# A change to a kernel

A Trainium2 kernel in raw Bass. Each change is traced through the code before it is run; then its result is given, and at the end why.

## The inputs

From the reference program:

~~~python
D_MODEL = 1024
BATCH = 1
SEQ = 1024
DEPTH = 1
DEC_BATCH = 1
DEC_SEQ = 32
PAST_LEN = 256
CHUNK = 64
HEAD_DIM = 64
A_HEADS = D_MODEL // (2 * HEAD_DIM)
A_KV_HEADS = max(1, A_HEADS // 4)
WINDOW = 128
A_PREV_CHUNKS = -(-WINDOW // CHUNK)
A_ROWS = A_PREV_CHUNKS * CHUNK
B_HEADS = D_MODEL // (2 * HEAD_DIM)
B_PREV_CHUNKS = 8
B_ROWS = B_PREV_CHUNKS * CHUNK
REL_CLIP = 128
ROT_DIM = HEAD_DIM // 4
ROPE_THETA = 500000.0
N_GROUPS = 4
EXPERTS_PER_GROUP = 8
TOP_K = 2
EXPERT_FF = D_MODEL // 4
RMS_EPS = 1e-6
MASK_VALUE = -1e30
A_Q = A_HEADS * HEAD_DIM
A_KV = A_KV_HEADS * HEAD_DIM
B_W = B_HEADS * HEAD_DIM
IN_SPLITS = (A_Q, A_Q + A_KV, A_Q + 2 * A_KV, A_Q + 2 * A_KV + B_W, A_Q + 2 * A_KV + 2 * B_W)
IN_WIDTH = A_Q + 2 * A_KV + 3 * B_W
MIX_WIDTH = A_Q + B_W
kernel_name = 'hymba_swa_sink_chunkband_hmoe_step'
~~~

The reference program's inputs, by name, type and shape:

~~~text
x_prompt: float32 [1, 1024, 1024]
x_sample: float32 [1, 32, 1024]
cache_a_k: float32 [1, 1, 128, 2, 64]
cache_a_v: float32 [1, 1, 128, 2, 64]
cache_b_k: float32 [1, 1, 256, 8, 64]
cache_b_v: float32 [1, 1, 256, 8, 64]
norm1: float32 [1, 1024]
w_in: float32 [1, 1024, 2304]
q_norm_a: float32 [1, 64]
k_norm_a: float32 [1, 64]
q_norm_b: float32 [1, 64]
k_norm_b: float32 [1, 64]
sinks_a: float32 [1, 8]
rel_bias_b: float32 [1, 8, 257]
out_norm_a: float32 [1, 512]
out_norm_b: float32 [1, 512]
w_out: float32 [1, 1024, 1024]
norm2: float32 [1, 1024]
w_router_group: float32 [1, 1024, 4]
b_router_group: float32 [1, 4]
w_router_expert: float32 [1, 4, 1024, 8]
b_router_expert: float32 [1, 4, 8]
w_gate: float32 [1, 4, 8, 1024, 256]
w_up: float32 [1, 4, 8, 1024, 256]
w_down: float32 [1, 4, 8, 256, 1024]
~~~

## The kernel

This version passes the check below. Parts that the changes do not touch are left out, as marked.

~~~python
import numpy as np
import concourse.bass as bass
from concourse import mybir
from contextlib import ExitStack
F32 = mybir.dt.float32
BF16 = mybir.dt.bfloat16
I32 = mybir.dt.int32
ALU = mybir.AluOpType
ACT = mybir.ActivationFunctionType
AXX = mybir.AxisListType.X
D = 1024
P = 128
KD = D // P
SEQ, DEC = 1024, 32
NT = SEQ // P + 1
ROWS = NT * P
HD = 64
HEADS = 8
CACHE_A, CACHE_B = 128, 256
EPS = 1e-6
NG, NE, FF = 4, 32, 256
NR = NG + NE
NBLOCK = 48
NINFO = NBLOCK + 3
KW = 5 * P
EW = 2 * KD * FF + 2 * D
W_PART = ((0, KD * FF), (KD * FF, 2 * KD * FF), (2 * KD * FF, EW))
FAR = 1 << 20
BIG = 1e30
CHUNK = (512, 256, 512, 512, 512)
Z_BANK = (0, 1, 2, 3, 1)
CHUNK_AT = (0, 4096, 6144, 10240, 14336)
class Chain:
    def __init__(self, eng, sem):
        self.eng, self.sem, self.base, self.k, self.i, self.per = eng, sem, 0, 0, None, 0
    def enter(self, i, per):
        self.i, self.per, self.k, self.base = i, per, 0, self.base + self.k
    def leave(self, times):
        assert self.k == self.per, (self.k, self.per)
        self.base, self.k, self.i = self.base + times * self.per, 0, None
    def link(self, ins):
        ins.then_inc(self.sem, 1)
        self.k += 1
        v = self.base + self.k
        v = v if self.i is None else self.i * self.per + v
        self.eng.wait_ge(self.sem, v)
def tile_keys(t):
    if t == NT - 1:
        return ([(ROWS, CACHE_A), (SEQ, DEC)], [(ROWS, CACHE_B), (SEQ, DEC)])
    a, b = max(0, t - 1), max(0, t - 4)
    return ([(a * P, (t + 1 - a) * P)], [(b * P, (t + 1 - b) * P)])
def build(nc, d, o):
    ctx = ExitStack()
    with ctx:
        def sem(name):
            return ctx.enter_context(nc.semaphore(name))
        arena = ctx.enter_context(nc.sbuf_tensor("arena", [P, 52700], F32))
        ps = ctx.enter_context(nc.psum_tensor("ps", [P, 8 * 512], F32))
        top = [0]
        def place(n, at=None):
            a = top[0] if at is None else at
            if at is None:
                top[0] += n
            assert a + n <= 52700, (a, n)
            return arena[:, a:a + n]
# ... lines 66 to 69 left out
        sinks = place(HEADS)
# ... lines 71 to 75 left out
        negm = place(2 * 16).rearrange("p (b c) -> p b c", b=2)
        mx = place(2)
        psum_e = place(2 * 16).rearrange("p (b c) -> p b c", b=2)
        esink = place(HEADS)
        rden = place(16)
# ... lines 81 to 87 left out
        qt = place(NT * D).rearrange("p (t g c) -> p t g c", t=NT, g=8)
        row = qt.rearrange("p t g c -> p t (g c)")
# ... lines 90 to 92 left out
        KC = ROWS + CACHE_B
        ktb = place(4 * KC).rearrange("p (g c) -> p g c", g=4)
        KCA = ROWS + CACHE_A
        kta = place(KCA)
# ... lines 97 to 129 left out
        def rt(n):
            return place(NT * n).rearrange("p (t c) -> p t c", t=NT)
        gmx, gsum, gp, idx, v1, v2, e12 = (rt(1) for _ in range(7))
        w12 = rt(2)
# ... lines 134 to 153 left out
        dtop = [free_from]
        def dplace(n):
            dtop[0] += n
            return place(n, dtop[0] - n)
        wx = [dplace(EW) for _ in range(4)][::-1]
        assert rtop <= free_from + 2 * EW
        xg = dplace(4 * D).rearrange("p (b c) -> p b c", b=4)
        xgt = dplace(2 * D).rearrange("p (b k c) -> p b k c", b=2, k=KD)
        yb = dplace(4 * D).rearrange("p (b c) -> p b c", b=4)
        sil = dplace(FF).rearrange("p (b c) -> p b c", b=2)
        hd = dplace(FF).rearrange("p (b c) -> p b c", b=2)
        hdt = dplace(FF).rearrange("p (b c) -> p b c", b=2)
        def bank(n, a=0, b=512):
            return ps[:, n * 512 + a:n * 512 + b]
        o_ps = bank(5)
        SCORES_AT = (0, 512)
        h2d = nc.dram_tensor("h2_rows", [ROWS, D], F32).ap()
        s_const = sem("constants_loaded")
        s_win = [sem(f"w_in{c}_loaded") for c in range(5)]
        s_xt = [sem(f"xt{j}_loaded") for j in range(2)]
        s_xr = [sem(f"xrow{j}_loaded") for j in range(2)]
        s_cache = sem("caches_loaded")
        s_mask = sem("masks_loaded")
        s_bload = sem("bias_loaded")
        s_cload = sem("stage_c_weights_loaded")
        s_xc = [sem(f"residual{j}_loaded") for j in range(2)]
        s_rload = sem("routing_constants_loaded")
        s_xg = sem("xt_scaled")
        s_eps = sem("eps_ready")
        s_ss26 = sem("head_squares_summed")
        s_rs26 = sem("head_rstd_ready")
        s_ssx = sem("x_squares_summed")
        s_rsx = sem("x_rstd_ready")
        s_z = sem("z_chunks_made")
        s_zev = sem("z_chunks_copied")
        s_zn = sem("z_normed")
        s_tr = sem("z_transposed")
        s_tea = sem("transposes_copied_by_act")
        s_tev = sem("transposes_copied_by_dve")
        s_qk = sem("scores_made")
        s_sp = sem("scores_biased")
        s_p = sem("probs_ready")
        s_pt = sem("probs_transposed")
        s_ptv = sem("probs_t_copied_by_dve")
        s_pta = sem("probs_t_copied_by_act")
        s_pv = sem("heads_summed")
        s_es = sem("sinks_exp")
        s_nsk = sem("sinks_shifted")
        s_on = sem("mixer_out_divided")
        s_so = sem("mixer_squares_summed")
        s_og = sem("mixer_out_normed")
        s_t1 = sem("mixer_out_transposed")
        s_ota = sem("ot_copied_by_act")
        s_otv = sem("ot_copied_by_dve")
        s_op = sem("out_projected")
# ... lines 209 to 231 left out
        s_x2o = sem("residual_stored")
        s_w = [[sem(f"expert{j}_{part}_loaded") for part in ("half0", "half1", "down")] for j in range(4)]
        s_g = [sem(f"rows_gathered{j}") for j in range(4)]
        s_gi = sem("indices_copied")
# ... lines 236 to 238 left out
        s_xv = sem("rows_t_copied_by_dve")
        s_gu = sem("gate_up_made")
        s_sil = sem("silu_ready")
        s_h = sem("hidden_ready")
        s_ht = sem("hidden_transposed")
        s_hta = sem("hidden_t_copied")
        s_y = sem("expert_out_made")
        s_ya = sem("expert_out_copied_by_act")
        s_yv = sem("expert_out_copied_by_dve")
        s_add = sem("expert_out_added")
        s_kv = sem("states_stored")
        s_dve = sem("dve_own")
        s_act = sem("act_own")
        s_pool = sem("pool_own")
        C_TR, C_H = 5, 3
        units = [(t, m, h) for t in range(NT) for h in range(HEADS) for m in (0, 1)]
        NU = len(units)
        def unit_info(u):
            t, m, h = units[u]
            segs = tile_keys(t)[m]
            tiles, c = [], 0
            for col, n in segs:
                for k in range(0, n, P):
                    tiles.append((c + k, (col + k) // P, min(P, n - k)))
                c += n
            return t, m, h, segs, tiles, c
        def stat_at(m, h):
            return h // 4 * 8 + m * 4 + h % 4
        def first_bias(t, m):
            if t == NT - 1:
                return 0 if m == 0 else 2 * P
            return ((1 - min(t, 1)) if m == 0 else (4 - min(t, 4))) * P
        def pieces(do, u):
            for t in (u // 16 - 2, u // 16 - 1):
                if 0 <= t < NT:
                    do(t, u - 16 * (t + 1))
        block = ctx.enter_context(nc.Block())
        @block.sync
        def _(sp_):
            def load_x(t, j):
                sp_.dma_start(xt[:, j], d["xT"][t]).then_inc(s_xt[j], 16)
                sp_.dma_start(xr[:, j], d["x"][t]).then_inc(s_xr[j], 16)
            load_x(0, 0)
# ... lines 282 to 299 left out
            sp_.wait_ge(s_zev, 5 + 5 * NT)
            sp_.dma_start(o["kb_p"], ktb[:, :, SEQ - 512:SEQ]).then_inc(s_kv, 16)
            sp_.dma_start(o["ka_p"], kta[:, SEQ - P:SEQ]).then_inc(s_kv, 16)
            sp_.dma_start(o["vb_p"], vb[:, 4:8, :]).then_inc(s_kv, 16)
            sp_.dma_start(o["va_p"], va[:, 7, :]).then_inc(s_kv, 16)
            sp_.dma_start(o["kb_s"], ktb[:, :, SEQ:SEQ + DEC]).then_inc(s_kv, 16)
            sp_.dma_start(o["ka_s"], kta[:, SEQ:SEQ + DEC]).then_inc(s_kv, 16)
            sp_.dma_start(o["vb_s"], vb[0:DEC, 8, :]).then_inc(s_kv, 16)
            sp_.dma_start(o["va_s"], va[0:DEC, 8, :]).then_inc(s_kv, 16)
            def store_rows(t):
                sp_.wait_ge(s_x2, 2 * (t + 1))
                sp_.dma_start(o["y"][t * P:(t + 1) * P, :], row[:, t]).then_inc(s_x2o, 16)
                sp_.wait_ge(s_h2, t + 1)
                sp_.dma_start(h2d[t * P:(t + 1) * P, :], h2[:, t % 2]).then_inc(s_h2o[t % 2], 16)
            for t in range(NT):
# ... lines 315 to 317 left out
                if t >= 1:
                    store_rows(t - 1)
            sp_.wait_ge(s_pv, NU)
            sp_.wait_ge(s_kv, 16 * 8)
            for dst, name in ((c_tri32, "tri32"), (c_steps, "steps"), (c_block, "block"), (c_iota, "iota")):
                sp_.dma_start(dst, d[name].partition_broadcast(P)).then_inc(s_rload, 16)
            for dst, name in ((c_valid, "valid"), (c_far, "far"), (c_token, "token"), (tri, "tri"), (ones, "ones")):
                sp_.dma_start(dst, d[name]).then_inc(s_rload, 16)
            sp_.dma_start(c_row, d["row"].partition_broadcast(P)).then_inc(s_rload, 16)
            sp_.dma_start(c_part, d["part"]).then_inc(s_rload, 16)
            store_rows(NT - 1)
            sp_.wait_ge(s_ctl, 1)
            nb = sp_.value_load(ctl[0:1, NINFO:NINFO + 1], min_val=17, max_val=NBLOCK)
            with sp_.Fori(0, NBLOCK // 4) as i:
                for j in range(4):
                    with sp_.If(i * 4 + j < nb):
# ... lines 334 to 338 left out
                        for part, (c0, c1) in enumerate(W_PART):
                            sp_.dma_start(wx[j][:, c0:c1], d["wexp"][bass.ds(e, 1), :, c0:c1].rearrange("a p c -> p (a c)")
                                          ).then_inc(s_w[j][part], 16)
        @block.gpsimd
        def _(pool):
# ... lines 344 to 346 left out
            def scale_x(wait, j):
                pool.wait_ge(s_xt[j], wait)
                nc.gpsimd.tensor_tensor(xt[:, j], xt[:, j], gain, ALU.mult).then_inc(s_xg, 1)
            scale_x(16, 0)
            with pool.Fori(0, 4) as i:
                scale_x(i * 16 + 16, 1)
                scale_x(i * 16 + 32, 0)
            pool.wait_ge(s_pv, NU)
            pool.wait_ge(s_rv, NT)
            pool.wait_ge(s_h2o[0], 16 * 5)
# ... lines 357 to 366 left out
            def gather(b, j):
                chain.link(nc.gpsimd.tensor_copy(gidx[:, j:j + 1], slot_token[:, bass.ds(b, 1)]))
                pool.sem_inc(s_gi, 1)
                pool.indirect_dma_start(
                    out=xg[:, j], out_offset=None, in_=h2d,
                    in_offset=bass.IndirectOffsetOnAxis(ap=gidx[:, j:j + 1], axis=0),
                    bounds_check=row_bound, oob_is_err=False).then_inc(s_g[j], 16)
            for b in range(3):
                gather(b, b)
            with pool.Fori(0, NBLOCK // 4) as i:
                chain.enter(i, 8)
                for j in range(4):
                    b = i * 4 + j
                    with pool.If(b < nb):
# ... lines 381 to 387 left out
                        pool.indirect_dma_start(
                            out=o["y"], out_offset=bass.IndirectOffsetOnAxis(ap=sidx[:, j % 2:j % 2 + 1], axis=0),
                            in_=yb[:, j], in_offset=None, bounds_check=row_bound,
                            oob_is_err=False, compute_op=ALU.add).then_inc(s_add, 16)
            added = pool.value_load(ctl[0:1, NINFO + 1:NINFO + 2], min_val=16, max_val=16 * (NBLOCK + 4))
            pool.wait_ge(s_add, added)
            pool.wait_ge(s_kv, 16 * 8)
        @block.scalar
        def _(act):
            for c in range(5):
                act.dma_start(w_in[:, CHUNK_AT[c]:CHUNK_AT[c] + KD * CHUNK[c]],
                              d["w_in"][:, CHUNK_AT[c]:CHUNK_AT[c] + KD * CHUNK[c]]).then_inc(s_win[c], 16)
                if c == 0:
# ... lines 401 to 403 left out
                    act.dma_start(rope, d["rope"]).then_inc(s_const, 16)
                    act.dma_start(sinks, d["sinks"].partition_broadcast(P)).then_inc(s_const, 16)
                    act.dma_start(rbias, d["rbias"].partition_broadcast(P)).then_inc(s_const, 16)
            act.dma_start(maska, d["maska"]).then_inc(s_mask, 16)
            act.dma_start(maskb, d["maskb"]).then_inc(s_mask, 16)
            act.dma_start(ktb[:, :, ROWS:], d["ckb"]).then_inc(s_cache, 16)
            act.dma_start(kta[:, ROWS:], d["cka"]).then_inc(s_cache, 16)
            act.dma_start(vb[:, NT:, :], d["cvb"]).then_inc(s_cache, 16)
            act.dma_start(va[:, NT, :], d["cva"]).then_inc(s_cache, 16)
# ... lines 413 to 415 left out
            def rstd(out, ms):
                chain.link(nc.scalar.activation(out, ms, ACT.Ln, bias=eps))
                return nc.scalar.activation(out, out, ACT.Exp, scale=-0.5)
# ... lines 419 to 421 left out
            def square_x(wait, sq1, j):
                act.wait_ge(s_xr[j], wait)
                nc.scalar.activation(xr[:, j], xr[:, j], ACT.Square, scale=D ** -0.5,
                                     accum_out=ssx[:, j:j + 1]).then_inc(s_ssx, 5)
                act.wait_ge(s_ssx, sq1)
                rstd(rsx[:, j:j + 1], ssx[:, j:j + 1]).then_inc(s_rsx, 1)
# ... lines 428 to 440 left out
            def heads_rstd(t1):
                act.wait_ge(s_ss26, t1)
                rstd(rs26, ss26).then_inc(s_rs26, 1)
            def transposes_out(t4, tt, col):
                act.wait_ge(s_tr, t4 + C_TR + 1)
                q = qt[:, tt, 0:4, :] if isinstance(tt, int) else qt[:, bass.ds(tt, 1), 0:4, :].rearrange("p a g c -> p (a g) c")
                nc.scalar.activation(q, bank(5).rearrange("p (g c) -> p g c", g=4), ACT.Copy,
                                     scale=HD ** -0.5).then_inc(s_tea, 1)
                act.wait_ge(s_tr, t4 + C_TR + 2)
                nc.scalar.activation(ktb[:, :, bass.ds(col, P)], bank(6).rearrange("p (g c) -> p g c", g=4),
                                     ACT.Copy).then_inc(s_tea, 1)
# ... lines 452 to 463 left out
            def copy_pt(u):
                _, _, _, _, tiles, _ = unit_info(u)
                cut = (len(tiles) + 1) // 2
                act.wait_ge(s_pt, u + 1)
                rest = tiles[cut:]
                if not rest:
                    act.sem_inc(s_pta, 1)
                    return
                if u >= 2:
                    act.wait_ge(s_pv, u - 1)
                c0 = cut * P
                full = [x for x in rest if x[2] == P]
                ins = None
                if full:
                    c1 = c0 + len(full) * P
                    ins = nc.scalar.activation(pt[:, u % 2, c0:c1], bank(4, 0, c1 - c0), ACT.Copy)
                    c0 = c1
                if len(full) < len(rest):
                    n = rest[-1][2]
                    ins = nc.scalar.activation(pt[0:n, u % 2, c0:c0 + P], bank(4, len(full) * P, len(full) * P + P)[0:n],
                                               ACT.Copy)
                ins.then_inc(s_pta, 1)
            def squares_out(t):
                act.wait_ge(s_on, 2 * (t + 1))
                if t >= 1:
                    act.wait_ge(s_og, 2 * t)
                for m in range(2):
                    ins = nc.scalar.activation(junk[:, 512 * m:512 * m + 512], row[:, t, 512 * m:512 * m + 512], ACT.Square,
                                               scale=512 ** -0.5, accum_out=sso[:, m:m + 1])
                chain.link(ins)
                rstd(rso, sso).then_inc(s_so, 1)
            def act_pieces(t, g):
                if g == 6:
                    act.wait_ge(s_t1, 2 * t + 1)
                    nc.scalar.activation(ot[:, 0:4], bank(6).rearrange("p (g c) -> p g c", g=4), ACT.Copy).then_inc(s_ota, 1)
                if g == 15:
                    act.wait_ge(s_x2, 2 * (t + 1))
                    chain.link(nc.scalar.activation(junk, row[:, t], ACT.Square, scale=D ** -0.5, accum_out=ss2))
                    rstd(rs2, ss2).then_inc(s_s2, 1)
                if g == 18:
                    act.wait_ge(s_t2, 2 * t + 1)
                    nc.scalar.activation(h2t[:, 0:4], bank(6).rearrange("p (g c) -> p g c", g=4), ACT.Copy).then_inc(s_h2a, 1)
            for u in range(NU):
                t, m, h, segs, tiles, width = unit_info(u)
                k = u % 16
                if u >= 3:
                    copy_pt(u - 3)
                act.wait_ge(s_sp, u + 1)
                c = stat_at(m, h)
                nc.scalar.activation(sp[:, u % 4, 0:width], sp[:, u % 4, 0:width], ACT.Exp,
                                     bias=negm[:, t % 2, c:c + 1], accum_out=psum_e[:, t % 2, c:c + 1]).then_inc(s_p, 1)
                if k % 8 == 7:
                    half = k // 8
                    act.wait_ge(s_nsk, 2 * t + half + 1)
                    part = esink[:, 4 * half:4 * half + 4]
                    nc.scalar.activation(part, part, ACT.Exp).then_inc(s_es, 1)
                if k == 3 and t >= 1:
                    squares_out(t - 1)
                pieces(act_pieces, u)
            for u in range(NU - 3, NU):
                copy_pt(u)
            squares_out(NT - 1)
            for u in range(NU, NU + 22):
                pieces(act_pieces, u)
            for n, (t0, t1) in enumerate(((0, NT - 1), (NT - 1, NT))):
                act.wait_ge(s_gx, n + 1)
                nc.scalar.activation(gex[:, t0:t1], gex[:, t0:t1], ACT.Exp).then_inc(s_gxe, 1)
                act.wait_ge(s_v12, n + 1)
                nc.scalar.activation(e12[:, t0:t1], e12[:, t0:t1], ACT.Exp).then_inc(s_v12e, 1)
            act.sem_inc(s_ya, 1)
# ... lines 534 to 536 left out
            def rows_t_out(b3, jj):
                act.wait_ge(s_bx, b3)
                nc.scalar.activation(xgt[:, jj, 0:4], bank(2).rearrange("p (g c) -> p g c", g=4), ACT.Copy).then_inc(s_xa, 1)
            def hidden_t_out(made, f):
                act.wait_ge(s_ht, made)
                nc.scalar.activation(hdt[:, f], bank((4, 7)[f], 0, P), ACT.Copy).then_inc(s_hta, 1)
# ... lines 543 to 558 left out
        def _(dve):
# ... lines 560 to 563 left out
            def norm_z(t5, tt, t1, j):
# ... lines 565 to 569 left out
                link(nc.vector.tensor_reduce(ss26, sqh, AXX, ALU.add))
                nc.vector.tensor_scalar(ss26, ss26, 1.0 / HD, None, ALU.mult).then_inc(s_ss26, 1)
                dve.wait_ge(s_rs26, t1)
                link(nc.vector.tensor_tensor(sqh, zh, rs26.unsqueeze(2).broadcast_to([P, 26, HD]), ALU.mult))
# ... lines 574 to 577 left out
                rp = rope[:, tt, :] if isinstance(tt, int) else rope[:, bass.ds(tt, 1), :].rearrange("p a c -> p (a c)")
                cos = rp[:, 0:8].unsqueeze(1).broadcast_to([P, 10, 8])
                sin = rp[:, 8:16].unsqueeze(1).broadcast_to([P, 10, 8])
                x1, x2 = zh[:, 0:10, 0:8], zh[:, 0:10, 8:16]
                tmp = sqh[:, 0:10]
                nc.vector.tensor_tensor(tmp[:, :, 0:8], x1, cos, ALU.mult)
                nc.vector.tensor_tensor(tmp[:, :, 8:16], x2, sin, ALU.mult)
                nc.vector.tensor_tensor(tmp[:, :, 16:24], x2, cos, ALU.mult)
                link(nc.vector.tensor_tensor(tmp[:, :, 24:32], x1, sin, ALU.mult))
                nc.vector.tensor_tensor(x1, tmp[:, :, 0:8], tmp[:, :, 8:16], ALU.subtract)
                nc.vector.tensor_tensor(x2, tmp[:, :, 16:24], tmp[:, :, 24:32], ALU.add).then_inc(s_zn, 1)
            def transposes_out(t4, tt, col):
                dve.wait_ge(s_tr, t4 + C_TR + 3)
                q = qt[:, tt, 4:8, :] if isinstance(tt, int) else qt[:, bass.ds(tt, 1), 4:8, :].rearrange("p a g c -> p (a g) c")
                nc.vector.tensor_scalar(q, bank(7).rearrange("p (g c) -> p g c", g=4), HD ** -0.5, None,
                                        ALU.mult).then_inc(s_tev, 1)
                dve.wait_ge(s_tr, t4 + C_TR + 4)
                nc.vector.tensor_copy(kta[:, bass.ds(col, P)], bank(4, 0, P)).then_inc(s_tev, 1)
            norm_z(0, 0, 1, 0)
            with dve.Fori(0, 4) as i:
# ... lines 598 to 605 left out
            def copy_pt(u):
                _, _, _, _, tiles, _ = unit_info(u)
                cut = (len(tiles) + 1) // 2
                dve.wait_ge(s_pt, u + 1)
                if u >= 2:
                    dve.wait_ge(s_pv, u - 1)
                full = [x for x in tiles[:cut] if x[2] == P]
                assert len(full) == cut
                nc.vector.tensor_copy(pt[:, u % 2, 0:cut * P], bank(3, 0, cut * P)).then_inc(s_ptv, 1)
            def reciprocals(t, half):
                dve.wait_ge(s_p, 16 * t + 8 * (half + 1))
                dve.wait_ge(s_es, 2 * t + half + 1)
                s8 = psum_e[:, t % 2, 8 * half:8 * half + 8]
                r8 = rden[:, 8 * half:8 * half + 8]
                nc.vector.tensor_copy(r8[:, 4:8], s8[:, 4:8])
                link(nc.vector.tensor_tensor(r8[:, 0:4], s8[:, 0:4], esink[:, 4 * half:4 * half + 4], ALU.add))
                link(nc.vector.reciprocal(r8, r8))
            def divide(t, half):
                dve.wait_ge(s_pv, 16 * t + 8 * (half + 1))
                for m in range(2):
                    a, c = 512 * m + 256 * half, 8 * half + 4 * m
                    ins = nc.vector.tensor_tensor(row[:, t, a:a + 256].rearrange("p (h c) -> p h c", c=HD),
                                                  o_ps[:, 256 * m:256 * m + 256].rearrange("p (h c) -> p h c", c=HD),
                                                  rden[:, c:c + 4].unsqueeze(2).broadcast_to([P, 4, HD]), ALU.mult)
                ins.then_inc(s_on, 1)
            def norm_out(t):
                dve.wait_ge(s_so, t + 1)
                if t == 0:
                    dve.wait_ge(s_cload, 16 * 4)
                for m in range(2):
                    part = row[:, t, 512 * m:512 * m + 512]
                    nc.vector.scalar_tensor_tensor(part, part, rso[:, m:m + 1], g_o[:, 512 * m:512 * m + 512],
                                                   ALU.mult, ALU.mult).then_inc(s_og, 1)
            def dve_pieces(t, g):
                if g == 6:
                    dve.wait_ge(s_t1, 2 * t + 2)
                    nc.vector.tensor_copy(ot[:, 4:8], bank(7).rearrange("p (g c) -> p g c", g=4)).then_inc(s_otv, 1)
                if g in (11, 15):
                    n = (g - 11) // 4
                    dve.wait_ge(s_op, 2 * t + n + 1)
                    if n == 0:
                        dve.wait_ge(s_xc[t % 2], 16 * (t // 2 + 1))
                    nc.vector.tensor_tensor(row[:, t, 512 * n:512 * n + 512], bank(6 + n),
                                            xc[:, t % 2, 512 * n:512 * n + 512], ALU.add).then_inc(s_x2, 1)
                if g == 16:
                    dve.wait_ge(s_s2, t + 1)
                    if t >= 2:
                        dve.wait_ge(s_h2o[t % 2], 16 * (t // 2))
                        dve.wait_ge(s_t2, 2 * (t - 1))
                    nc.vector.scalar_tensor_tensor(h2[:, t % 2], row[:, t], rs2, g2, ALU.mult, ALU.mult).then_inc(s_h2, 1)
                if g == 18:
                    dve.wait_ge(s_t2, 2 * t + 2)
                    nc.vector.tensor_copy(h2t[:, 4:8], bank(7).rearrange("p (g c) -> p g c", g=4)).then_inc(s_h2v, 1)
                if g == 20:
                    dve.wait_ge(s_r, t + 1)
                    nc.vector.tensor_copy(lt[0:NR], bank(6, 0, P)[0:NR]).then_inc(s_lt, 1)
                if g == 21:
                    dve.wait_ge(s_lg, t + 1)
                    nc.vector.tensor_tensor(logits[:, t], bank(7, 0, NR), rbias, ALU.add).then_inc(s_rv, 1)
            for u in range(NU):
                t, m, h, segs, tiles, width = unit_info(u)
                k = u % 16
                c = stat_at(m, h)
                if t == 0 and m == 1:
                    if h == 0:
                        dve.wait_ge(s_bload, 16)
                    link(nc.vector.tensor_tensor(bm[:, h], bm[:, h], maskb, ALU.add))
                if u >= 3:
                    copy_pt(u - 3)
                dve.wait_ge(s_qk, u + 1)
                if u >= 4:
                    dve.wait_ge(s_pt, u - 3)
                b0 = first_bias(t, m)
                at = SCORES_AT[m]
                add = bm[:, h, b0:b0 + width] if m else maska[:, b0:b0 + width]
                link(nc.vector.tensor_tensor_reduce(
                    out=sp[:, u % 4, 0:width], in0=ps[:, at:at + width], in1=add, scale=1.0,
                    scalar=sinks[:, h:h + 1] if m == 0 else -3e38, op0=ALU.add, op1=ALU.max,
                    accum_out=mx[:, u % 2:u % 2 + 1]))
                nc.vector.tensor_scalar(negm[:, t % 2, c:c + 1], mx[:, u % 2:u % 2 + 1], -1.0, None,
                                        ALU.mult).then_inc(s_sp, 1)
                if k == 11:
                    divide(t, 0)
                if k == 3 and t >= 1:
                    divide(t - 1, 1)
                if k == 4 and t >= 1:
                    norm_out(t - 1)
                if k % 8 == 7:
                    half = k // 8
                    dve.wait_ge(s_sp, u + 1)
                    nc.vector.tensor_tensor(esink[:, 4 * half:4 * half + 4], sinks[:, 4 * half:4 * half + 4],
                                            negm[:, t % 2, 8 * half:8 * half + 4], ALU.add).then_inc(s_nsk, 1)
                if k == 9:
                    reciprocals(t, 0)
                if k == 1 and t >= 1:
                    reciprocals(t - 1, 1)
                pieces(dve_pieces, u)
            for u in range(NU - 3, NU):
                copy_pt(u)
            reciprocals(NT - 1, 1)
            divide(NT - 1, 1)
            norm_out(NT - 1)
            for u in range(NU, NU + 8):
                pieces(dve_pieces, u)
            dve.wait_ge(s_rload, 16 * 11)
            tt_, ts_, red = nc.vector.tensor_tensor, nc.vector.tensor_scalar, nc.vector.tensor_reduce
            def wide(x, n):
                return x.broadcast_to([P, x.shape[1], n])
            def top_one(values, best, scratch, at, hot, iota, n):
                link(red(best, values, AXX, ALU.max))
                link(tt_(scratch, values, wide(best, n), ALU.is_lt))
                link(ts_(scratch, scratch, 1000.0, None, ALU.mult))
                link(tt_(scratch, scratch, iota, ALU.add))
                link(red(at, scratch, AXX, ALU.min))
                link(tt_(hot, iota, wide(at, n), ALU.is_equal))
            def choose(t0, t1):
                dve.wait_ge(s_rv, t1)
# ... lines 723 to 725 left out
                gl, el = logit[:, :, 0:NG], logit[:, :, NG:NR]
                iota4 = c_iota[:, 0:NG].unsqueeze(1).broadcast_to([P, n, NG])
                iota32 = c_iota.unsqueeze(1).broadcast_to([P, n, NE])
                top_one(gl, gmx_, geq_, idx_, goh_, iota4, NG)
                tt_(gex_, gl, wide(gmx_, NG), ALU.subtract).then_inc(s_gx, 1)
                link(ts_(geq_, goh_, BIG, -BIG, ALU.mult, ALU.add))
                e4 = el.rearrange("p t (g e) -> p t g e", g=NG)
                m4 = m32_.rearrange("p t (g e) -> p t g e", g=NG)
                for g in range(NG):
                    ins = tt_(m4[:, :, g], e4[:, :, g], wide(goh_[:, :, g:g + 1], 8), ALU.mult)
                link(ins)
                for g in range(NG):
                    ins = tt_(m4[:, :, g], m4[:, :, g], wide(geq_[:, :, g:g + 1], 8), ALU.add)
                link(ins)
                top_one(m32_, v1_, eq_, idx_, oh1_, iota32, NE)
# ... lines 741 to 744 left out
                link(tt_(eq_, oh1_, oh2_, ALU.add))
                tt_(mb[:, t0:t1], eq_, wide(c_valid[:, t0:t1].unsqueeze(2), NE), ALU.mult).then_inc(s_mb, 1)
            choose(0, NT - 1)
            for u in range(NU + 8, NU + 22):
# ... lines 749 to 758 left out
            link(ts_(cmpb, incl, c_part, None, ALU.is_le))
            red(bexp, cmpb, AXX, ALU.add).then_inc(s_bx1, 1)
            dve.wait_ge(s_bx2, 1)
            link(ts_(ctlf[0:1, 0:NINFO], ps[0:1, 512:512 + NINFO], NE - 1.0, None, ALU.min))
# ... lines 763 to 785 left out
            for n0, n1 in ((0, NT - 1), (NT - 1, 2 * NT)):
                n = n1 - n0
                def pairs(x, c):
                    return x.rearrange("p t k -> p (t k)")[:, n0:n1].unsqueeze(2).broadcast_to([P, n, c])
# ... lines 790 to 792 left out
                tt_(in_block[:, n0:n1, 0], hot, pairs(c_token, NINFO), ALU.mult)
                tt_(in_block[:, n0:n1, 1], hot, pairs(w12, NINFO), ALU.mult).then_inc(s_in, 1)
            dve.wait_ge(s_tab, 1)
            ts_(slot_token, bank(1, 0, NINFO), float(FAR), None, ALU.add)
# ... lines 797 to 801 left out
            def rows_t_out(b3, jj):
                dve.wait_ge(s_bx, b3)
                nc.vector.tensor_copy(xgt[:, jj, 4:8], bank(3).rearrange("p (g c) -> p g c", g=4)).then_inc(s_xv, 1)
            rows_t_out(3, 0)
            with dve.Fori(0, NBLOCK // 4) as i:
                for j in range(4):
                    b = i * 4 + j
                    with dve.If(b < nb):
                        gate = slot_weight[:, bass.ds(b, 1)]
                        for f in range(2):
                            dve.wait_ge(s_sil, i * 8 + (2 * j + f + 1))
                            nc.vector.scalar_tensor_tensor(hd[:, f], bank(f, P, 2 * P), gate,
                                                           sil[:, f], ALU.mult, ALU.mult).then_inc(s_h, 1)
                        rows_t_out(i * 4 + (j + 4), (j + 1) % 2)
                        dve.wait_ge(s_y, i * 8 + (2 * j + 10))
# ... lines 817 to 819 left out
        def _(pe):
            mm = nc.tensor.matmul
            pe.sem_inc(s_z, 1)
            pe.sem_inc(s_tr, C_TR)
            pe.sem_inc(s_y, 8)
            pe.sem_inc(s_bx, 2)
            def project(t5, t1, j, first=False):
                pe.wait_ge(s_xg, t1)
                for c in range(5):
                    if first:
                        pe.wait_ge(s_win[c], 16)
                    pe.wait_ge(s_zev, t5 + {1: 5, 4: 7}.get(c, c + 1))
                    for k in range(KD):
                        a = CHUNK_AT[c] + k * CHUNK[c]
                        ins = mm(bank(Z_BANK[c], 0, CHUNK[c]), xt[:, j, k, :], w_in[:, a:a + CHUNK[c]],
                                 start=(k == 0), stop=(k == KD - 1))
                    ins.then_inc(s_z, 1)
            def transposes(t2, t1, j):
                pe.wait_ge(s_zn, t1)
                for c0, n, bk, at, freed, v in ((0, 4, 5, 0, s_tea, 1), (1152, 4, 6, 0, s_tea, 2),
                                                (640, 4, 7, 0, s_tev, 1), (512, 1, 4, 0, s_tev, 2)):
                    pe.wait_ge(freed, t2 + v)
                    for g in range(n):
                        ins = nc.tensor.transpose(bank(bk, at + g * P, at + g * P + P), z[:, j, c0 + g * P:c0 + g * P + P], ident)
                    ins.then_inc(s_tr, 1)
            project(0, 1, 0, first=True)
            pe.wait_ge(s_const, 16 * 6)
            with pe.Fori(0, 4) as i:
                for j in range(2):
                    project(i * 10 + 5 * (j + 1), i * 2 + (j + 2), 1 - j)
                    transposes(i * 4 + 2 * j, i * 2 + (j + 1), j)
            transposes(2 * (NT - 1), NT, 0)
            def scores(u):
                if u >= NU:
                    return
                t, m, h, segs, tiles, width = unit_info(u)
                if u >= 2:
                    pe.wait_ge(s_sp, u - 1)
                half, g = (h // 4, h % 4) if m == 0 else (h % 2, 4 + h // 2)
                a = half * HD
                q = qt[a:a + HD, t, g, :]
                kt = kta[a:a + HD] if m == 0 else ktb[a:a + HD, g - 4]
                out0 = SCORES_AT[m]
                c, runs = 0, []
                for col, n in segs:
                    k = 0
                    while k < n:
                        at = out0 + c + k
                        step = min(n - k, 512 - at % 512)
                        runs.append((at, step, col + k))
                        k += step
                    c += n
                for at, step, col in runs:
                    ins = mm(ps[:, at:at + step], q, kt[:, col:col + step], start=True, stop=True)
                ins.then_inc(s_qk, 1)
            def transpose_probs(u):
                t, m, h, segs, tiles, width = unit_info(u)
                pe.wait_ge(s_p, u + 1)
                if u >= 1:
                    pe.wait_ge(s_ptv, u)
                    pe.wait_ge(s_pta, u)
                cut = (len(tiles) + 1) // 2
                for i, (c, _, n) in enumerate(tiles):
                    dst = bank(3, i * P, i * P + P) if i < cut else bank(4, (i - cut) * P, (i - cut) * P + P)
                    ins = nc.tensor.transpose(dst[0:n], sp[:, u % 4, c:c + n], ident)
                ins.then_inc(s_pt, 1)
            def values(u):
                t, m, h, segs, tiles, width = unit_info(u)
                pe.wait_ge(s_ptv, u + 1)
                pe.wait_ge(s_pta, u + 1)
                if u % 8 == 0 and u >= 8:
                    pe.wait_ge(s_on, u // 8)
                at = 256 * m + h % 4 * HD
                for i, (c, vt, n) in enumerate(tiles):
                    v = va[0:n, vt, (h // 4) * HD:(h // 4 + 1) * HD] if m == 0 else vb[0:n, vt, h * HD:(h + 1) * HD]
                    ins = mm(o_ps[:, at:at + HD], pt[0:n, u % 2, i * P:i * P + P], v,
                             start=(i == 0), stop=(i == len(tiles) - 1))
                ins.then_inc(s_pv, 1)
            def pe_pieces(t, g):
                if g == 5:
                    pe.wait_ge(s_og, 2 * (t + 1))
                    if t >= 1:
                        pe.wait_ge(s_lt, t)
                    for c in range(KD):
                        if c == 4 and t >= 1:
                            pe.wait_ge(s_rv, t)
                        ins = nc.tensor.transpose(bank(6 + c // 4, c % 4 * P, c % 4 * P + P), row[:, t, c * P:c * P + P], ident)
                        if c % 4 == 3:
                            ins.then_inc(s_t1, 1)
                if 7 <= g < 15:
# ... lines 910 to 914 left out
                    for c in range(2 * quarter, 2 * quarter + 2):
                        ins = mm(bank(6 + n), ot[:, c], w_out[:, c, 512 * n:512 * n + 512], start=(c == 0), stop=(c == KD - 1))
                    if quarter == 3:
                        ins.then_inc(s_op, 1)
# ... lines 919 to 921 left out
                        ins = nc.tensor.transpose(bank(6 + c // 4, c % 4 * P, c % 4 * P + P), h2[:, t % 2, c * P:c * P + P], ident)
                        if c % 4 == 3:
                            ins.then_inc(s_t2, 1)
                if g == 19:
                    pe.wait_ge(s_h2a, t + 1)
                    pe.wait_ge(s_h2v, t + 1)
                    for c in range(KD):
                        ins = mm(bank(6, 0, P)[0:NR], wr[:, c], h2t[:, c], start=(c == 0), stop=(c == KD - 1))
                    ins.then_inc(s_r, 1)
                if g == 20:
                    pe.wait_ge(s_lt, t + 1)
                    nc.tensor.transpose(bank(7, 0, NR), lt[0:NR], ident[0:NR, 0:NR]).then_inc(s_lg, 1)
            pe.wait_ge(s_cache, 16 * 4)
            scores(0)
            for u in range(NU):
                scores(u + 1)
                if u >= 2:
                    transpose_probs(u - 2)
                if u >= 3:
                    values(u - 3)
                pieces(pe_pieces, u)
            for u in range(NU, NU + 3):
                if u < NU + 2:
                    transpose_probs(u - 2)
                values(u - 3)
            for u in range(NU, NU + 22):
                pieces(pe_pieces, u)
            pe.wait_ge(s_mb, 2)
            pe.wait_ge(s_rv, NT)
            for t in range(NT):
                for s in range(t + 1):
                    mm(ps[:, t * NE:t * NE + NE], tri if s == t else ones, mb[:, s], start=(s == 0), stop=(s == t))
            for s in range(NT):
                ins = mm(ps[:, NT * NE:NT * NE + NE], ones, mb[:, s], start=(s == 0), stop=(s == NT - 1))
            ins.then_inc(s_cum, 1)
            pe.wait_ge(s_bx1, 1)
            mm(ps[0:1, 512:512 + P], bexp, ident, start=True, stop=True).then_inc(s_bx2, 1)
            for n in range(2 * NT):
                if n in (0, NT - 1):
                    pe.wait_ge(s_in, 1 if n == 0 else 2)
                ins = mm(bank(1, 0, 2 * NINFO), in_row[:, n], in_block[:, n].rearrange("p a c -> p (a c)"),
                         start=(n == 0), stop=(n == 2 * NT - 1))
            ins.then_inc(s_tab, 1)
            pe.wait_ge(s_slot, 1)
            nb = pe.value_load(ctl[0:1, NINFO:NINFO + 1], min_val=17, max_val=NBLOCK)
            def rows_t(wait, jj):
                pe.wait_ge(s_g[jj], wait)
                for g in range(8):
                    ins = nc.tensor.transpose(bank(2 + g // 4, g % 4 * P, g % 4 * P + P), xg[:, jj, g * P:g * P + P], ident)
                ins.then_inc(s_bx, 1)
            def hidden_t(made, f):
                pe.wait_ge(s_h, made)
                nc.tensor.transpose(bank((4, 7)[f], 0, P), hd[:, f], ident).then_inc(s_ht, 1)
# ... lines 975 to 1003 left out
INS = ["xT", "x", "w_in", "g1", "ident", "g64", "rope", "sinks", "rbias", "ckb", "cka", "cvb", "cva", "bias", "maskb",
       "maska", "g_o", "w_out", "g2", "wr", "tri32", "steps", "block", "iota", "valid", "far", "token", "row", "part",
       "tri", "ones", "wexp"]
OUTS = {"y": [ROWS, D], "ka_p": [P, P], "va_p": [P, P], "kb_p": [P, 4, 512], "vb_p": [P, 4, 512],
        "ka_s": [P, DEC], "va_s": [DEC, P], "kb_s": [P, 4, DEC], "vb_s": [DEC, 512]}
def kernel(**inputs):
# ... lines 1010 to 1014 left out
    L = {}
# ... lines 1016 to 1072 left out
    for name in INS:
        arr = np.ascontiguousarray(L[name])
        arrays["in_" + name] = arr
        d[name] = nc.dram_tensor("in_" + name, arr.shape, mybir.dt.from_np(arr.dtype), kind="ExternalInput").ap()
    for name, shape in OUTS.items():
        o[name] = nc.dram_tensor("out_" + name, shape, F32, kind="ExternalOutput").ap()
# ... lines 1079 to 1081 left out
    def keys_b(k, n):
        return np.ascontiguousarray(k.transpose(2, 1, 0)).reshape(1, 1, n, 8, HD)
# ... lines 1084 to 1089 left out
~~~

## The check

Each version is built for the chip and then run in the instruction-level simulator with its race detector on. The run must end, and the outputs must be finite and agree with the reference within bounds. A version can fail by a data race, a semaphore race, a deadlock, NaN or inf, wrong values, a read of memory that it has not written, or a refusal by the build. The simulator fills memory that was never written with NaN and refuses most reads of bytes that still belong to an earlier tile. The race detector takes semaphore waits and drains, with what follows from them, as order. Queue order serves between TensorE's matmuls and transposes, except in the row-tile case below; on another engine it does not order a compute instruction's write after an earlier compute instruction's read, whatever the distance. It also counts as data races, when nothing orders them, two engines on one PSUM bank and 32-partition quadrant, reads included; two matmuls from different row tiles of one tiling mode into one bank and quadrant; and two Pool instructions in which different Q7 cores both read or both write the same 16 partitions, the cores being counted from each operand's start partition. A wait on an engine's compute instruction covers its earlier compute instructions. Most reads of SBUF or PSUM bytes last written under another tensor's name are refused, padding included.

## Change 1, to the kernel above

~~~diff
--- before.py
+++ after.py
@@ -166,7 +166,8 @@
         def bank(n, a=0, b=512):
             return ps[:, n * 512 + a:n * 512 + b]
         o_ps = bank(5)
-        SCORES_AT = (0, 512)
+        def scores_at(u, width):
+            return 0 if u % 2 == 0 else 1024 - max(0, width - 512)
         h2d = nc.dram_tensor("h2_rows", [ROWS, D], F32).ap()
         s_const = sem("constants_loaded")
         s_win = [sem(f"w_in{c}_loaded") for c in range(5)]
@@ -190,7 +191,8 @@
         s_tr = sem("z_transposed")
         s_tea = sem("transposes_copied_by_act")
         s_tev = sem("transposes_copied_by_dve")
-        s_qk = sem("scores_made")
+        s_qk = [sem("scores0_made"), sem("scores1_made")]
+        s_fifth = sem("fifth_key_tile_scored")
         s_sp = sem("scores_biased")
         s_p = sem("probs_ready")
         s_pt = sem("probs_transposed")
@@ -251,7 +253,7 @@
         s_act = sem("act_own")
         s_pool = sem("pool_own")
         C_TR, C_H = 5, 3
-        units = [(t, m, h) for t in range(NT) for h in range(HEADS) for m in (0, 1)]
+        units = [(t, m, (j + 4 * s, 2 * j + s)[m]) for t in range(NT) for j in range(4) for m in (0, 1) for s in (0, 1)]
         NU = len(units)
         def unit_info(u):
             t, m, h = units[u]
@@ -263,7 +265,9 @@
                 c += n
             return t, m, h, segs, tiles, c
         def stat_at(m, h):
-            return h // 4 * 8 + m * 4 + h % 4
+            return h // 4 * 8 + 4 + h % 4 if m else h % 4 // 2 * 8 + h // 4 * 2 + h % 2
+        def sink_part(x, half):
+            return x.rearrange("p (s h) -> p s h", s=2)[:, :, 2 * half:2 * half + 2]
         def first_bias(t, m):
             if t == NT - 1:
                 return 0 if m == 0 else 2 * P
@@ -515,7 +519,7 @@
                 if k % 8 == 7:
                     half = k // 8
                     act.wait_ge(s_nsk, 2 * t + half + 1)
-                    part = esink[:, 4 * half:4 * half + 4]
+                    part = sink_part(esink, half)
                     nc.scalar.activation(part, part, ACT.Exp).then_inc(s_es, 1)
                 if k == 3 and t >= 1:
                     squares_out(t - 1)
@@ -618,15 +622,21 @@
                 s8 = psum_e[:, t % 2, 8 * half:8 * half + 8]
                 r8 = rden[:, 8 * half:8 * half + 8]
                 nc.vector.tensor_copy(r8[:, 4:8], s8[:, 4:8])
-                link(nc.vector.tensor_tensor(r8[:, 0:4], s8[:, 0:4], esink[:, 4 * half:4 * half + 4], ALU.add))
+                link(nc.vector.tensor_tensor(r8[:, 0:4].rearrange("p (s h) -> p s h", s=2),
+                                             s8[:, 0:4].rearrange("p (s h) -> p s h", s=2), sink_part(esink, half), ALU.add))
                 link(nc.vector.reciprocal(r8, r8))
             def divide(t, half):
                 dve.wait_ge(s_pv, 16 * t + 8 * (half + 1))
                 for m in range(2):
-                    a, c = 512 * m + 256 * half, 8 * half + 4 * m
-                    ins = nc.vector.tensor_tensor(row[:, t, a:a + 256].rearrange("p (h c) -> p h c", c=HD),
-                                                  o_ps[:, 256 * m:256 * m + 256].rearrange("p (h c) -> p h c", c=HD),
-                                                  rden[:, c:c + 4].unsqueeze(2).broadcast_to([P, 4, HD]), ALU.mult)
+                    c = 8 * half + 4 * m
+                    out = row[:, t, 512 * m:512 * m + 512]
+                    if m == 0:
+                        out = out.rearrange("p (s h c) -> p s h c", s=2, c=HD)[:, :, 2 * half:2 * half + 2]
+                    else:
+                        out = out.rearrange("p (a s h c) -> p a s h c", a=2, s=2, c=HD)[:, half]
+                    ins = nc.vector.tensor_tensor(out, o_ps[:, 256 * m:256 * m + 256].rearrange("p (s h c) -> p s h c", s=2, c=HD),
+                                                  rden[:, c:c + 4].rearrange("p (s h) -> p s h", s=2).unsqueeze(3).broadcast_to([P, 2, 2, HD]),
+                                                  ALU.mult)
                 ins.then_inc(s_on, 1)
             def norm_out(t):
                 dve.wait_ge(s_so, t + 1)
@@ -672,11 +682,13 @@
                     link(nc.vector.tensor_tensor(bm[:, h], bm[:, h], maskb, ALU.add))
                 if u >= 3:
                     copy_pt(u - 3)
-                dve.wait_ge(s_qk, u + 1)
+                dve.wait_ge(s_qk[u % 2], u // 2 + 1)
+                if width > 512 and u % 2 == 0:
+                    dve.wait_ge(s_qk[1], u // 2 + 1)
                 if u >= 4:
                     dve.wait_ge(s_pt, u - 3)
                 b0 = first_bias(t, m)
-                at = SCORES_AT[m]
+                at = scores_at(u, width)
                 add = bm[:, h, b0:b0 + width] if m else maska[:, b0:b0 + width]
                 link(nc.vector.tensor_tensor_reduce(
                     out=sp[:, u % 4, 0:width], in0=ps[:, at:at + width], in1=add, scale=1.0,
@@ -693,8 +705,9 @@
                 if k % 8 == 7:
                     half = k // 8
                     dve.wait_ge(s_sp, u + 1)
-                    nc.vector.tensor_tensor(esink[:, 4 * half:4 * half + 4], sinks[:, 4 * half:4 * half + 4],
-                                            negm[:, t % 2, 8 * half:8 * half + 4], ALU.add).then_inc(s_nsk, 1)
+                    nc.vector.tensor_tensor(sink_part(esink, half), sink_part(sinks, half),
+                                            negm[:, t % 2, 8 * half:8 * half + 4].rearrange("p (s h) -> p s h", s=2),
+                                            ALU.add).then_inc(s_nsk, 1)
                 if k == 9:
                     reciprocals(t, 0)
                 if k == 1 and t >= 1:
@@ -849,29 +862,41 @@
                     project(i * 10 + 5 * (j + 1), i * 2 + (j + 2), 1 - j)
                     transposes(i * 4 + 2 * j, i * 2 + (j + 1), j)
             transposes(2 * (NT - 1), NT, 0)
+            wide = [u for u in range(0, NU, 2) if unit_info(u)[5] > 512]
+            fifths = {u: n + 1 for n, u in enumerate(wide)}
             def scores(u):
                 if u >= NU:
                     return
-                t, m, h, segs, tiles, width = unit_info(u)
                 if u >= 2:
-                    pe.wait_ge(s_sp, u - 1)
-                half, g = (h // 4, h % 4) if m == 0 else (h % 2, 4 + h // 2)
-                a = half * HD
-                q = qt[a:a + HD, t, g, :]
-                kt = kta[a:a + HD] if m == 0 else ktb[a:a + HD, g - 4]
-                out0 = SCORES_AT[m]
-                c, runs = 0, []
-                for col, n in segs:
-                    k = 0
-                    while k < n:
-                        at = out0 + c + k
-                        step = min(n - k, 512 - at % 512)
-                        runs.append((at, step, col + k))
-                        k += step
-                    c += n
-                for at, step, col in runs:
-                    ins = mm(ps[:, at:at + step], q, kt[:, col:col + step], start=True, stop=True)
-                ins.then_inc(s_qk, 1)
+                    pe.wait_ge(s_sp, u)
+                runs = []
+                for v in (u, u + 1):
+                    t, m, h, segs, tiles, width = unit_info(v)
+                    c = scores_at(v, width)
+                    for col, n in segs:
+                        k = 0
+                        while k < n:
+                            step = min(n - k, 512 - c % 512)
+                            runs.append((v, c, step, col + k))
+                            c, k = c + step, k + step
+                first = [r for r in runs if r[0] == u]
+                second = [r for r in runs if r[0] == u + 1]
+                if width > 512:
+                    first, second = first[::-1], second[::-1]
+                for a, b in zip(first, second):
+                    for v, at, step, col in (a, b):
+                        t, m, h = units[v]
+                        g = h % 4 if m == 0 else h // 2
+                        r = v % 2 * HD
+                        q = qt[r:r + HD, t, 4 * m + g, :]
+                        kt = kta[r:r + HD] if m == 0 else ktb[r:r + HD, g]
+                        if at // 512 == 1 and v % 2 == 1:
+                            pe.wait_ge(s_fifth, fifths[u])
+                        ins = mm(ps[:, at:at + step], q, kt[:, col:col + step], start=True, stop=True)
+                        if at // 512 == 1 and v % 2 == 0:
+                            ins.then_inc(s_fifth, 1)
+                        if (v, at, step, col) in (first[-1], second[-1]):
+                            ins.then_inc(s_qk[v % 2], 1)
             def transpose_probs(u):
                 t, m, h, segs, tiles, width = unit_info(u)
                 pe.wait_ge(s_p, u + 1)
@@ -889,7 +914,7 @@
                 pe.wait_ge(s_pta, u + 1)
                 if u % 8 == 0 and u >= 8:
                     pe.wait_ge(s_on, u // 8)
-                at = 256 * m + h % 4 * HD
+                at = stat_at(m, h) % 8 * HD
                 for i, (c, vt, n) in enumerate(tiles):
                     v = va[0:n, vt, (h // 4) * HD:(h // 4 + 1) * HD] if m == 0 else vb[0:n, vt, h * HD:(h + 1) * HD]
                     ins = mm(o_ps[:, at:at + HD], pt[0:n, u % 2, i * P:i * P + P], v,
@@ -934,12 +959,13 @@
             pe.wait_ge(s_cache, 16 * 4)
             scores(0)
             for u in range(NU):
-                scores(u + 1)
                 if u >= 2:
                     transpose_probs(u - 2)
                 if u >= 3:
                     values(u - 3)
                 pieces(pe_pieces, u)
+                if u % 2 == 1:
+                    scores(u + 1)
             for u in range(NU, NU + 3):
                 if u < NU + 2:
                     transpose_probs(u - 2)
~~~

### Trace

1. Hunks in order.
- `SCORES_AT` becomes `scores_at(u, width)`: PSUM banks 0 to 2.
- `s_qk` splits into two semaphores; `s_fifth` is new.
- `units` is reordered: per `j`, (m0, h=j), (m0, h=j+4), (m1, h=2j), (m1, h=2j+1).
- `stat_at` is remapped for m=0; `sink_part` views `esink`/`sinks` as [2,4].
- ACT sink Exp uses `sink_part`.
- `reciprocals` and `divide` get new views of `rden`, `row`, `o_ps`.
- DVE score waits and `at`.
- DVE `esink` add uses `sink_part`.
- PE `scores` works on pairs, rows 0-63 and 64-127.
- `values` writes at `stat_at(m, h) % 8 * HD`.
- `scores(u + 1)` moves to the end of odd trips.

2. Widths and places. m=0: t=0 gives 128, t=1..7 gives 256, t=8 gives 128+32=160. m=1: 128, 256, 384, 512 for t=0..3, 640 for t=4..7, 288 for t=8. Both units of a pair share t and m, so the leftover `width` after the loop is the pair's. Even units sit at 0; odd units at 1024 (bank 2) for width ≤512, at 896 for 640. For 640: even runs (0,512),(512,128); odd runs (896,128, col),(1024,512, col+128). Odd's DVE read `ps[:, 896:1536]` is contiguous and in key order. For t=8, m=1: even (0,256),(256,32); odd (1024,256),(1280,32). `zip` lengths match in every case.

3. Row tiles in one bank. Reversed, first = [(512,128),(0,512)], second = [(1024,512),(896,128)]. Issue: even bank 1, odd bank 2, even bank 0, odd bank 1. The two bank 1 writes come from different row tiles, which the Trainium skill's "PSUM — Partial Sum Buffer" says software must synchronise. The even write does `then_inc(s_fifth, 1)`; the odd write is preceded by `pe.wait_ge(s_fifth, fifths[u])`, counting 1..16 over the wide pairs. Does a narrow pair index `fifths[u]`? Narrow runs have `at // 512` of 0 or 2, so neither branch fires. One increment per instruction: the fifth increment sits on first[0], the `s_qk` increments on first[-1] and second[-1]. All matmuls are start and stop, so cleared bits harm nothing.

4. DVE read against PE writes within a pair. Narrow even unit: waits `s_qk[0] >= u//2+1`, reads bank 0 while the odd matmul writes bank 2: separate banks. Wide even unit reads banks 0 and 1, while the odd unit also writes bank 1; the added `dve.wait_ge(s_qk[1], u // 2 + 1)` covers second[-1], the (896,128) write. Odd unit: `s_qk[1]` sits on its last matmul, and a wait covers earlier PE instructions. Counts: one increment each per pair; u=143 waits 72, and 72 pairs are scored.

5. Overwrite of banks 0-2. `scores(u)` waits `s_sp >= u`, so units up to u-1 are reduced (the `negm` op follows a linked reduce). That wait descends from `s_qk` waits on the previous pair, so earlier matmuls from the other row tile into bank 1 are ordered too. Bank 2 at `scores(0)`: its previous user is z chunk 2, whose evacuation is in left-out lines. The printed chain is `transposes` waiting `s_zn >= NT`, after `norm_z` has normed columns 640 onward; bank 0 and 1 depend on the same chain, and the z copy must precede that norm by data. After attention, `mm(ps[:, t*NE...])` waits `s_mb`, from DVE after all reduces.

6. Are `qt`/`ktb` of the last tile ready? Tile 0's q is read at u=0 as before; the `scores(0)` position is unchanged, now adding unit 1 from the same tile. Tile 8's copies are covered through `s_sp` (DVE order) and `s_p` (ACT, via `transpose_probs`) long before u=128.

7. Deadlock. PE order: scores(0); trip 1: scores(2) waits `s_sp>=2`; trip 2: tp(0); trip 3: tp(1), values(0), scores(4) waits `s_sp>=4`. DVE trip 3: copy_pt(0) needs `s_pt>=1`, given in PE trip 2. In general, for odd u, scores(u+1) needs DVE trip u, which needs `s_pt>=u-2` (PE trip u-1), `s_pv>=u-4` (trip u-2), `s_qk` (trip u-2). It also needs all of DVE trip u-1. At k=11 `divide(t,0)` follows the `s_sp` increment and waits values(16t+7) from PE trip k=10. PE trip k=11 runs values(16t+8) needing `s_on>=2t+1`, which needs only DVE trip 11, whose scores came at trip 9; tp(u-2) needs ACT trip k=9. The same holds at k=3 with `divide(t-1,1)`.

8. Pieces. DVE pieces at g wait on PE pieces at g' ≤ g (g=20 waits `s_r` from 19; g=21 waits `s_lg` from PE g=20, which waits `s_lt` from DVE g=20). PE g=20 is even trip k=4; DVE trip 4 needs scores from trip 3, already issued. PE odd-trip pieces now precede scores(u+1), so may they wait on DVE trip u+1? g=5 waits `s_og` from DVE k=4, `s_lt`/`s_rv` from g=20/21 of the older tile (DVE k=4, 5; k=5 needs scores from trip 3). g=19 waits copies from g=18. The g=7..14 and g=17 waits are left out; their printed producers (g=6, 11, 15, 16) all lie at trips ≤ u. ACT g=15 follows DVE g=15, which needs `s_op` from PE g=14. No cycle forms.

9. Indices. Half 0 (k=0..7) holds m0 h=0,4,1,5 and m1 h=0..3. `stat_at(0,·)`: h0→0, h1→1, h4→2, h5→3, h2→8, h3→9, h6→10, h7→11. `sink_part(x,0)` picks [[0,1],[4,5]], matching stats 0..3 as (s h); half 1 picks [[2,3],[6,7]]. m1: h0..3→4..7, h4..7→12..15. `values`: m0 at slots 0..3 ×64, m1 at 256+h%4·64. `divide` m0 writes heads s·4+2·half+h of `row`, slot 2s+h; m1 writes head 4·half+2s+h. Both agree. Operands have three free dims, one PSUM input, on DVE.

10. q rows. `r = v % 2 * HD` equals s; m0 has h//4 = s, m1 has h%2 = s, group `4*m+g` equals the old g.

11. `row` aliases `qt`. `divide(t,0)` at k=11 now overwrites, for m0, columns 0:128 and 256:384, i.e. q groups g0 and g2; for m1 groups 4 and 5. Group g=h%4=j. Unit j=2, m0 is k=8,9: scored at PE trip 7, before values(16t+7) which `divide` waits for, so g2 is consumed. g4, g5 belong to j=0,1. Remaining readers k=10..15 use g6, g3, g7, untouched. `divide(t,1)` waits values(16t+15), after every score. The old 0:256 range differs, but each overwritten group is dead and ordered by `s_pv`.

12. `esink` reuse: the write for half at k=7 follows `reciprocals(t-1,0)` by linked DVE ops; ACT's earlier Exp is covered by `s_es`. Halves are disjoint elements. Bias `bm[:, h]` is masked once per m1 head at t=0, each head appearing once.

13. Weighing. Banks, counts, index maps and the alias all close. The riskiest new access is the odd unit's bank 1 write beside the even unit's, closed by `pe.wait_ge(s_fifth, fifths[u])` and, for the reader, `dve.wait_ge(s_qk[1], u // 2 + 1)`; next is the g2 overwrite, closed by the `s_pv` wait in `divide`. The forecast is a pass.

Verdict before the run: it passes the check (chance of passing: 80 in 100).

### Result

The version passed the check.

## Why change 1 passed

A near version failed with a data race:

~~~text
PsumBankConflict: PSUM bank conflict (core 0): PE WRITE(ps) and the earlier PE WRITE(ps) both use PSUM bank 1, partitions 0-31, and nothing orders them: the earlier instruction is PE instruction #926 and engine PE is only synchronized with PE instructions through #907. PSUM collision: two Tensor Engine matmuls from different row tiles (stationary operands at SBUF partitions 0 and 64, tiling mode 64x128) write the same PSUM bank quadrant (partitions 0-127 and 0-127) without ordering. The PE array runs different row tiles of one tiling mode concurrently; on trn2 this is NRT error 1004 (PSUM_COLLISION) at 4 or more fp32 columns per matmul and silently wrong sums at 1-2 columns.
[cut]
~~~

From that version to this one:

~~~diff
--- before.py
+++ after.py
@@ -193,4 +193,5 @@
         s_tev = sem("transposes_copied_by_dve")
         s_qk = [sem("scores0_made"), sem("scores1_made")]
+        s_fifth = sem("fifth_key_tile_scored")
         s_sp = sem("scores_biased")
         s_p = sem("probs_ready")
@@ -683,4 +684,6 @@
                     copy_pt(u - 3)
                 dve.wait_ge(s_qk[u % 2], u // 2 + 1)
+                if width > 512 and u % 2 == 0:
+                    dve.wait_ge(s_qk[1], u // 2 + 1)
                 if u >= 4:
                     dve.wait_ge(s_pt, u - 3)
@@ -860,4 +863,6 @@
                     transposes(i * 4 + 2 * j, i * 2 + (j + 1), j)
             transposes(2 * (NT - 1), NT, 0)
+            wide = [u for u in range(0, NU, 2) if unit_info(u)[5] > 512]
+            fifths = {u: n + 1 for n, u in enumerate(wide)}
             def scores(u):
                 if u >= NU:
@@ -886,5 +891,9 @@
                         q = qt[r:r + HD, t, 4 * m + g, :]
                         kt = kta[r:r + HD] if m == 0 else ktb[r:r + HD, g]
+                        if at // 512 == 1 and v % 2 == 1:
+                            pe.wait_ge(s_fifth, fifths[u])
                         ins = mm(ps[:, at:at + step], q, kt[:, col:col + step], start=True, stop=True)
+                        if at // 512 == 1 and v % 2 == 0:
+                            ins.then_inc(s_fifth, 1)
                         if (v, at, step, col) in (first[-1], second[-1]):
                             ins.then_inc(s_qk[v % 2], 1)
~~~

The riskiest place is PSUM bank 1 in the 16 pairs of width 640 (t=4..7, m=1). `scores_at` puts the even unit at 0 and the odd unit at 896, so the even run (512,128) from q rows 0-63 and the odd run (896,128) from rows 64-127 share that bank.

The rule comes from the Trainium skill's "PSUM — Partial Sum Buffer": software must order writes from different row tiles into one bank and quadrant. The message agrees, including error 1004.

`ins.then_inc(s_fifth, 1)` on the even write and `pe.wait_ge(s_fifth, fifths[u])` before the odd write supply that order. The near version lacked both, leaving only queue order. Its message names bank 1 and stationary partitions 0 and 64, so PE instruction #926 is likely the even run and the later write the odd run.

Before the change, only m=1 units wrote scores into bank 1, and `pe.wait_ge(s_sp, u - 1)` kept each behind the reduce of the previous one.

`dve.wait_ge(s_qk[1], u // 2 + 1)` keeps the even unit's read of bank 1 behind the odd write; a version lacking only that line was not run. The simulator pass settles nothing about the chip.

The trace in hindsight. Step 3 decided it: it listed the issue order as bank 1, 2, 0, 1, and closed the two bank 1 writes with `s_fifth`, counted 1..16. The near version's message shows that same hazard. Step 4 closed the reader's side, and step 11 the overwrite of q group 2.

Steps 5 and 8 rested partly on left-out lines. Step 5 inferred that bank 2 is evacuated before `scores(0)` from an unprinted z copy. Step 8 inferred the g=7..14 and g=17 waits from their producers. The pass settles both for the simulator run: no race on bank 2 and no deadlock.

To carry over. When a change issues matmuls from different row tiles back to back, list the PSUM bank of every run at the widest shape. Wherever two row tiles of one tiling mode meet in one bank and quadrant, check for a wait or an explicit drain between those writes, and for a wait that keeps the bank's reader behind both.
